# A change to a kernel

A Trainium2 kernel in Tile. Each change is traced through the code before it is run; then its result is given, and at the end why.

## The inputs

From the reference program:

~~~python
D_MODEL = 1024
BATCH = 1
SEQ = 1024
DEPTH = 2
DEC_BATCH = 8
DEC_SEQ = 8
PAST_LEN = 8192
PAGE_SIZE = 128
EPS = 1e-6
N_EVEN = (DEPTH + 1) // 2
N_ODD = DEPTH // 2
D_POOL = D_MODEL // 2
POOL_WINDOWS = (2, 4, 8, 16)
POOL_GROUPS = len(POOL_WINDOWS)
POOL_GC = D_POOL // POOL_GROUPS
POOL_PREV = max(POOL_WINDOWS) - 1
D_CONV = D_MODEL // 2
CONV_W = 3
D_AB_IN = D_POOL + 3 * D_CONV
D_SGU = D_MODEL
SGU_HEADS = 8
SGU_HD = D_SGU // SGU_HEADS
CHUNK = 128
D_FF = 4 * D_MODEL
kernel_name = "hybrid_pool_conv_sgu_decoder_step"
_drawn_inputs = setup_inputs
def setup_inputs(seed: int = 0) -> dict:
    key = jax.random.key(seed)
    ks = jax.random.split(key, 24)
    nrm = lambda k, shape, sc: jax.random.normal(k, shape, jnp.float32) * sc
    gain = lambda k, shape: 1.0 + 0.05 * jax.random.normal(k, shape, jnp.float32)
    return {
        "x_prompt": nrm(ks[0], (BATCH, SEQ, D_MODEL), 1.0),
        "x_sample": nrm(ks[1], (DEC_BATCH, DEC_SEQ, D_MODEL), 1.0),
        "state_pool": nrm(ks[2], (N_EVEN, DEC_BATCH, POOL_PREV, D_POOL), 1.0),
        "state_conv": nrm(ks[3], (N_EVEN, DEC_BATCH, CONV_W - 1, D_CONV), 1.0),
        "g_mix_pre": gain(ks[4], (DEPTH, D_MODEL)),
        "g_mix_post": gain(ks[5], (DEPTH, D_MODEL)),
        "g_ffn_pre": gain(ks[6], (DEPTH, D_MODEL)),
        "g_ffn_post": gain(ks[7], (DEPTH, D_MODEL)),
        "w_in_ab": nrm(ks[8], (N_EVEN, D_MODEL, D_AB_IN), D_MODEL ** -0.5),
        "w_pool_grp": nrm(ks[9], (N_EVEN, POOL_GROUPS, POOL_GC, POOL_GC), POOL_GC ** -0.5),
        "pool_scale": gain(ks[10], (N_EVEN, D_POOL)),
        "conv_w": nrm(ks[11], (N_EVEN, CONV_W, D_CONV), CONV_W ** -0.5),
        "w_out_ab": nrm(ks[12], (N_EVEN, D_POOL + D_CONV, D_MODEL), (D_POOL + D_CONV) ** -0.5),
        "w_uv": nrm(ks[13], (N_ODD, D_MODEL, 2 * D_SGU), D_MODEL ** -0.5),
        "g_v": gain(ks[14], (N_ODD, D_SGU)),
        "w_spatial": nrm(ks[15], (N_ODD, SGU_HEADS, CHUNK, CHUNK), CHUNK ** -0.5),
        "b_spatial": gain(ks[16], (N_ODD, SGU_HEADS, CHUNK)),
        "w_out_c": nrm(ks[17], (N_ODD, D_SGU, D_MODEL), D_SGU ** -0.5),
        "w_up": nrm(ks[18], (DEPTH, D_MODEL, D_FF), D_MODEL ** -0.5),
        "w_down": nrm(ks[19], (DEPTH, D_FF, D_MODEL), D_FF ** -0.5),
    }
def setup_inputs(seed=0):
    import zlib
    import numpy as np
    out = dict(_drawn_inputs(seed))
    spreads = {}
    factors = {}
    for name, (base, spread) in spreads.items():
        noise = np.random.default_rng([zlib.crc32(name.encode()), seed]).standard_normal(out[name].shape)
        drawn = base * np.exp(spread * noise) if base else spread * noise
        out[name] = __import__('jax').numpy.asarray(drawn.astype(out[name].dtype))
    for name, factor in factors.items():
        out[name] = (out[name] * factor).astype(out[name].dtype)
    return out
~~~

## The kernel

This version passes the check below.

~~~python
from collections import deque
from contextlib import ExitStack
import concourse.bass as bass
import concourse.tile as tile
from concourse import mybir
from concourse.masks import make_identity
from concourse._compat import with_exitstack
F32 = mybir.dt.float32
F32R = mybir.dt.float32r
AF = mybir.ActivationFunctionType
ALU = mybir.AluOpType
AX = mybir.AxisListType
P = 128
D = 1024
KT = D // P
EPS = 1e-6
CH = [(0, 384), (384, 384), (768, 320)]
NC = len(CH)
PROMPT2 = 256
NSLOT = 8
E_STEPS = 1
U_STEPS = 7
F_STEPS = 3
WINDOWS = (2, 4, 8, 16)
G_MIX_PRE, G_MIX_POST, G_FFN_PRE, G_FFN_POST, G_V, G_PS, G_CW = 0, 16, 32, 48, 64, 72, 76
class Weights:
    def __init__(self, nc, raw_pool, w_pool):
        self.nc, self.raw_pool, self.w_pool = nc, raw_pool, w_pool
        self.src, self.tiles, self.plan = [], {}, deque()
        self.started = 0
    def add(self, shape, views):
        ids = []
        for v in views:
            ids.append(len(self.src))
            self.src.append((shape, v))
        return ids
    def col(self, w, c0):
        v = w.rearrange("(k p) n -> p k n", p=P)[:, :, c0:c0 + P]
        self.plan.append((4, self.add((4, P), [v[:, 0:4], v[:, 4:8]])))
    def rows(self, w, starts):
        vs = [w[r:r + P, :].rearrange("p (k n) -> p k n", k=KT) for r in starts]
        lo = self.add((4, P), [v[:, 0:4] for v in vs])
        hi = self.add((4, P), [v[:, 4:8] for v in vs])
        for p in zip(lo, hi):
            self.plan.append((4, list(p)))
    def blk(self, w, k0, c0):
        v = w.rearrange("(k p) n -> p k n", p=P)[:, k0:k0 + 4, c0:c0 + 256]
        self.plan.append((2, self.add((2, 256), [v[:, 0:2], v[:, 2:4]])))
    def take(self, k):
        return [self.plan.popleft() for _ in range(k)]
    def prep(self):
        if self.started == len(self.src):
            return
        nc, i = self.nc, self.started
        self.started += 1
        (a, b), v = self.src[i]
        wt = self.w_pool.tile([P, 2, a, b], F32R, name="w", tag="w")
        self.tiles[i] = wt
        raw = self.raw_pool.tile([P, a, b], F32, name="raw", tag="raw")
        nc.sync.dma_start(out=raw, in_=v)
        nc.scalar.copy(out=wt[:, 0], in_=raw)
        nc.vector.tensor_tensor(out=wt[:, 1], in0=raw, in1=wt[:, 0].bitcast(F32), op=ALU.subtract)
    def get(self, piece, k):
        per, ids = piece
        t = self.tiles[ids[k // per]]
        return t[:, 0, k % per, :], t[:, 1, k % per, :]
    def done(self, piece, half=None):
        for s in (0, 1) if half is None else (half,):
            del self.tiles[piece[1][s]]
            self.prep()
@with_exitstack
def decoder_step(ctx: ExitStack, tc: tile.TileContext, I, O):
    nc = tc.nc
    (y_prompt, y_sample, npool_p, npool_s, nconv_p, nconv_s, nv_s) = O
    const = ctx.enter_context(tc.tile_pool(name="const", bufs=1))
    h_pool = ctx.enter_context(tc.tile_pool(name="h", bufs=1))
    a_pool = ctx.enter_context(tc.tile_pool(name="acc", bufs=1))
    x_pool = ctx.enter_context(tc.tile_pool(name="x", bufs=1))
    f_pool = ctx.enter_context(tc.tile_pool(name="f", bufs=3))
    w_pool = ctx.enter_context(tc.tile_pool(name="w", bufs=NSLOT))
    raw_pool = ctx.enter_context(tc.tile_pool(name="raw", bufs=3))
    rb_pool = ctx.enter_context(tc.tile_pool(name="rb", bufs=1))
    mix_pool = ctx.enter_context(tc.tile_pool(name="mix", bufs=1))
    bh_pool = ctx.enter_context(tc.tile_pool(name="bh", bufs=3))
    tmp_pool = ctx.enter_context(tc.tile_pool(name="tmp", bufs=5))
    sm = ctx.enter_context(tc.tile_pool(name="sm", bufs=2))
    ps_pool = ctx.enter_context(tc.tile_pool(name="ps", bufs=6, space=bass.MemoryType.PSUM))
    aux_pool = ctx.enter_context(tc.tile_pool(name="aux", bufs=2, space=bass.MemoryType.PSUM))
    dram = ctx.enter_context(tc.tile_pool(name="dram", bufs=1, space=bass.MemoryType.DRAM))
    W = Weights(nc, raw_pool, w_pool)
    def psum():
        return ps_pool.tile([P, 512], F32, name="ps", tag="ps")
    def aux():
        return aux_pool.tile([P, 512], F32, name="aux", tag="aux")
    def tmp():
        return tmp_pool.tile([P, 384], F32, name="tmp", tag="tmp")
    def fslot(c, dtype=F32R):
        return f_pool.tile([P, 2, CH[c][1]], dtype, name=f"f{c}", tag=f"f{c}")
    bg = deque()
    def pump(k):
        while k > 0 and bg:
            try:
                next(bg[0])
                k -= 1
            except StopIteration:
                bg.popleft()
    def drain():
        while bg:
            pump(1)
    ident = const.tile([P, P], F32, name="ident")
    make_identity(nc, ident)
    fold = const.tile([P, P], F32, name="fold")
    nc.vector.memset(fold, 0.0)
    for a in range(-3, 4):
        nc.gpsimd.affine_select(out=fold, in_=fold, pattern=[[-1, P]], compare_op=ALU.not_equal,
                                fill=1.0 / D, base=32 * a, channel_multiplier=1)
    eps_t = const.tile([P, 1], F32, name="eps_t")
    nc.vector.memset(eps_t, EPS)
    rc = const.tile([P, 4, 16], F32, name="rc")
    for i, w in enumerate(WINDOWS):
        nc.vector.memset(rc[:, i, :], 1.0 / w)
        for t in range(w - 1):
            nc.vector.memset(rc[:, i, t:t + 1], 1.0 / (t + 1))
    stage = [a_pool.tile([P, 3 if c < 2 else 2, D], F32, name=f"st{c}", tag=f"acc{c}") for c in range(NC)]
    stage_s = h_pool.tile([P, D], F32, name="st_s", tag="hl2")
    def staged(c, j):
        return stage_s[0:64] if (c, j) == (2, 2) else stage[c][:, j]
    def load_tokens(c, js=(0, 1, 2)):
        for j in js:
            r = CH[c][0] + j * P
            src = I["x_sample"].rearrange("b t d -> (b t) d") if (c, j) == (2, 2) else I["x_prompt"][0, r:r + P, :]
            nc.sync.dma_start(out=staged(c, j), in_=src)
    warm = const.tile([P, 1], F32, name="warm")
    nc.scalar.activation(out=warm, in_=eps_t, func=AF.Sqrt)
    load_tokens(0, [0])
    gin = tmp_pool.tile([P, P], F32, name="gin", tag="tmp")
    for q, (nm, o, r, v) in enumerate((
        ("g_mix_pre", G_MIX_PRE, 16, "l (k p) -> (l k) p"),
        ("g_mix_post", G_MIX_POST, 16, "l (k p) -> (l k) p"),
        ("g_ffn_pre", G_FFN_PRE, 16, "l (k p) -> (l k) p"),
        ("g_ffn_post", G_FFN_POST, 16, "l (k p) -> (l k) p"),
        ("g_v", G_V, 8, "l (k p) -> (l k) p"),
        ("pool_scale", G_PS, 4, "l (k p) -> (l k) p"),
        ("conv_w", G_CW, 12, "l w (k p) -> (l w k) p"),
    )):
        nc.sync.dma_start(out=gin[o:o + r, :], in_=I[nm].rearrange(v, p=P))
        if q in (2, 5):
            load_tokens(0, [1 + q // 3])
    gp = aux()
    nc.tensor.transpose(gp[:, 0:88], gin[0:88, :], ident[0:88, 0:88])
    gains = const.tile([P, 88], F32, name="gains")
    nc.vector.tensor_copy(out=gains, in_=gp[:, 0:88])
    def gcol(j):
        return gains[:, j:j + 1]
    w_in, w_out = I["w_in_ab"][0], I["w_out_ab"][0]
    U_, X_, B_, C_ = 0, 512, 1024, 1536
    for i in range(4):
        for o in (C_, X_, U_) if i == 0 else (U_, C_, X_):
            W.col(w_in, o + i * P)
        if 0 < i < 3:
            W.rows(w_out, [(i - 1) * P, 512 + (i - 1) * P])
        W.col(w_in, B_ + i * P)
    W.rows(w_out, [2 * P, 512 + 2 * P, 3 * P, 512 + 3 * P])
    FFN_PLAN = [("U", [0, 1, 2, 3]), ("D", [0, 1]), ("U", [4]), ("D", [2, 3])]
    for b in range(2, 14):
        FFN_PLAN += [("U", [2 * b + 1, 2 * b + 2]), ("D", [2 * b, 2 * b + 1])]
    FFN_PLAN += [("U", [29, 30, 31]), ("E", [28, 29, 30, 31])]
    SGU_PLAN = [("U", [0, 1, 2]), ("D", [0, 1]), ("U", [3, 4]), ("D", [2, 3]), ("U", [5, 6, 7]), ("E", [4, 5, 6, 7])]
    def list_plan(plan, wu, wd):
        for kind, ts_ in plan:
            if kind == "U":
                for j in ts_:
                    W.col(wu, j * P)
            else:
                W.rows(wd, [j * P for j in ts_])
    list_plan(FFN_PLAN, I["w_up"][0], I["w_down"][0])
    for cb in range(4):
        for kh in range(2):
            W.blk(I["w_uv"][0], kh * 4, D + cb * 256)
    list_plan(SGU_PLAN, I["w_uv"][0], I["w_out_c"][0])
    list_plan(FFN_PLAN, I["w_up"][1], I["w_down"][1])
    take = W.take
    for _ in range(3):
        W.prep()
    load_tokens(1)
    for _ in range(NSLOT - 3):
        W.prep()
    load_tokens(2)
    def mm3(out, terms):
        last = len(terms) - 1
        for j, (lh, ll, rh, rl) in enumerate(terms):
            nc.tensor.matmul(out, lhsT=lh, rhs=rh, start=(j == 0), stop=False)
            nc.tensor.matmul(out, lhsT=lh, rhs=rl, start=False, stop=False)
            nc.tensor.matmul(out, lhsT=ll, rhs=rh, start=False, stop=(j == last))
    X, H, RB, ACC, VTOK = {}, {}, {}, {}, {}
    def up_unit(p, c):
        n = CH[c][1]
        h = H[c]
        ps = psum()
        mm3(ps[:, 0:n], [W.get(p, k) + (h[0][:, k, :], h[1][:, k, :]) for k in range(KT)])
        return ps[:, 0:n]
    def rsqrt_small(src, n):
        v = sm.tile([P, n], F32, name="v", tag="v")
        y = sm.tile([P, n], F32, name="y", tag="y")
        t = sm.tile([P, n], F32, name="t", tag="t")
        nc.scalar.activation(out=y, in_=src, func=AF.Sqrt, bias=eps_t)
        nc.vector.tensor_scalar(out=v, in0=src, scalar1=EPS, scalar2=None, op0=ALU.add)
        nc.vector.reciprocal(out=y, in_=y)
        nc.vector.tensor_tensor(out=t, in0=v, in1=y, op=ALU.mult)
        nc.vector.tensor_tensor(out=t, in0=t, in1=y, op=ALU.mult)
        nc.vector.tensor_scalar(out=t, in0=t, scalar1=-0.5, scalar2=1.5, op0=ALU.mult, op1=ALU.add)
        nc.vector.tensor_tensor(out=y, in0=t, in1=y, op=ALU.mult)
        return v, y
    def rstat(ss, n, out, vtok=None, rtok=None):
        nb = n // 32
        tr = tmp()
        nc.vector.transpose(out=tr[:, 0:n], in_=ss[:, 0:n])
        red = sm.tile([P, 12], F32, name="red", tag="red")
        nc.vector.reduce_sum(out=red[:, 0:nb], in_=tr[:, 0:n].rearrange("p (b f) -> p b f", f=32), axis=AX.X)
        yield
        ap = aux()
        nc.tensor.matmul(ap[:, 0:nb], lhsT=fold, rhs=red[:, 0:nb], start=True, stop=True)
        v, y = rsqrt_small(ap[:, 0:nb], nb)
        yield
        if out is not None:
            nc.vector.transpose(out=out, in_=y.unsqueeze(2).broadcast_to([P, nb, 32]))
        for dst, src, last in ((vtok, v, 192), (rtok, y, 256)):
            if dst is None:
                continue
            for a in range(4):
                q = slice(32 * a, 32 * a + 32)
                if nb == 12:
                    nc.vector.tensor_copy(out=dst[q, 0:3], in_=src[q, a:12:4])
                else:
                    nc.vector.tensor_copy(out=dst[q, 0:2], in_=src[q, a:8:4])
                    b = last // 32 + a
                    if b < nb:
                        nc.vector.tensor_copy(out=dst[q, 2:3], in_=src[q, b:b + 1])
        yield
    def sq_add(m, src, ss, n):
        if m == 0:
            nc.scalar.activation(out=ss[:, 0:n], in_=src, func=AF.Square)
        else:
            t = tmp()
            nc.scalar.activation(out=t[:, 0:n], in_=src, func=AF.Square)
            nc.gpsimd.tensor_tensor(out=ss[:, 0:n], in0=ss[:, 0:n], in1=t[:, 0:n], op=ALU.add)
    def pre_tile(c, m, g, ss, src=None):
        n, x, h = CH[c][1], X[c][:, m, :], H[c]
        v = x if src is None else src
        nc.scalar.activation(out=h[0][:, m, :], in_=v, func=AF.Copy, scale=gcol(g + m))
        nc.vector.scalar_tensor_tensor(out=h[1][:, m, :], in0=v, scalar=gcol(g + m),
                                       in1=h[0][:, m, :].bitcast(F32), op0=ALU.mult, op1=ALU.subtract)
        if src is not None:
            (nc.scalar.copy if m % 2 else nc.vector.tensor_copy)(out=x, in_=src)
        if ss is not None:
            sq_add(m, x, ss, n)
    xd = [dram.tile([P, KT * n], F32, name=f"xd{c}") for c, (off, n) in enumerate(CH)]
    def pre_end(c, ss, spill, vtok):
        n = CH[c][1]
        if spill:
            nc.scalar.dma_start(out=xd[c], in_=X[c].rearrange("p k n -> p (k n)"))
        RB[c] = rb_pool.tile([P, n], F32, name=f"rb{c}", tag=f"rb{c}")
        if vtok:
            VTOK[c] = const.tile([P, 3], F32, name=f"vtok{c}", tag=f"vt{c}")
        yield from rstat(ss, n, RB[c], VTOK[c] if vtok else None)
    def new_h(c):
        shape = [P, KT, CH[c][1]]
        H[c] = (h_pool.tile(shape, F32R, name=f"hh{c}", tag=f"hh{c}"), h_pool.tile(shape, F32R, name=f"hl{c}", tag=f"hl{c}"))
    def reload_x(c):
        n = CH[c][1]
        X[c] = x_pool.tile([P, KT, n], F32, name=f"x{c}", tag=f"x{c}")
        nc.sync.dma_start(out=X[c].rearrange("p k n -> p (k n)"), in_=xd[c])
    def boundary(c, ss1, gpost, gpre, spill, vtok):
        n, x, acc = CH[c][1], X[c], ACC[c]
        rt = fslot(c, F32)
        rb1, ss2 = rt[:, 0, :], rt[:, 1, :]
        yield from rstat(ss1, n, rb1)
        new_h(c)
        def scale(m):
            eng = nc.gpsimd if m % 2 else nc.vector
            eng.tensor_tensor(out=acc[:, m, :], in0=acc[:, m, :], in1=rb1, op=ALU.mult)
        scale(1)
        scale(0)
        for m in range(KT):
            if m % 2 == 0 and m + 3 < KT:
                scale(m + 3)
            if m % 2 == 1 and m + 1 < KT:
                scale(m + 1)
            nc.vector.scalar_tensor_tensor(out=x[:, m, :], in0=acc[:, m, :], scalar=gcol(gpost + m),
                                           in1=x[:, m, :], op0=ALU.mult, op1=ALU.add)
            pre_tile(c, m, gpre, ss2)
            yield
        yield from pre_end(c, ss2, spill, vtok)
    OT = {}
    def out_tiles(c):
        n, x = CH[c][1], X[c]
        ot = h_pool.tile([P, 3 if c < 2 else 2, D], F32, name=f"ot{c}", tag=f"hl{c}")
        OT[c] = [ot[:, j] for j in range(3 if c < 2 else 2)]
        if c == 2:
            OT[c].append(w_pool.tile([P, D], F32, name="ot_s", tag="w")[0:64])
        for j, o in enumerate(OT[c]):
            r = o.shape[0]
            for g in range(2):
                ps = psum()
                for q in range(4):
                    nc.tensor.transpose(ps[0:r, q * P:(q + 1) * P], x[:, g * 4 + q, j * P:j * P + r], ident)
                nc.scalar.copy(out=o[:, g * 512:(g + 1) * 512], in_=ps[0:r, :])
                yield
    def final(c, ss1, gpost):
        off, n = CH[c]
        acc = ACC[c]
        for m in range(KT):
            nc.scalar.activation(out=acc[:, m, :], in_=acc[:, m, :], func=AF.Copy, scale=gcol(gpost + m))
            yield
        rtok = const.tile([P, 3], F32, name=f"rtok{c}", tag=f"vt{c}")
        yield from rstat(ss1, n, None, None, rtok)
        for j, o in enumerate(OT[c]):
            r = o.shape[0]
            for g in range(2):
                ps = psum()
                for q in range(4):
                    nc.tensor.transpose(ps[0:r, q * P:(q + 1) * P], acc[:, g * 4 + q, j * P:j * P + r], ident)
                oh = o[:, g * 512:(g + 1) * 512]
                nc.vector.scalar_tensor_tensor(out=oh, in0=ps[0:r, :], scalar=rtok[0:r, j:j + 1], in1=oh,
                                               op0=ALU.mult, op1=ALU.add)
                cols = slice(g * 512, (g + 1) * 512)
                if r == P:
                    dst = y_prompt[0, off + j * P:off + (j + 1) * P, cols]
                else:
                    dst = y_sample.rearrange("b t d -> (b t) d")[:, cols]
                nc.sync.dma_start(out=dst, in_=oh)
                yield
    def down_unit(c, ws, fs, first, ss1=None, steps=0):
        n, acc = CH[c][1], ACC[c]
        for m in range(KT):
            ps = psum()
            mm3(ps[:, 0:n], [W.get(p, m) + (f[:, 0, :], f[:, 1, :]) for p, f in zip(ws, fs)])
            if first:
                nc.scalar.copy(out=acc[:, m, :], in_=ps[:, 0:n])
            else:
                nc.vector.tensor_tensor(out=acc[:, m, :], in0=ps[:, 0:n], in1=acc[:, m, :], op=ALU.add)
            if ss1 is not None:
                sq_add(m, acc[:, m, :], ss1, n)
            if c == NC - 1 and m % 4 == 3:
                for p in ws:
                    W.done(p, m // 4)
            pump(steps)
    def split_f(c, src, f=None):
        f = fslot(c) if f is None else f
        nc.scalar.copy(out=f[:, 0, :], in_=src)
        nc.vector.tensor_tensor(out=f[:, 1, :], in0=src, in1=f[:, 0, :].bitcast(F32), op=ALU.subtract)
        return f
    def spare(c, where):
        shape = [P, 2, CH[c][1]]
        if where == "h":
            return h_pool.tile(shape, F32R, name=f"fh{c}", tag=f"hh{c}")
        if c < 2:
            return a_pool.tile(shape, F32R, name=f"fa{c}", tag=f"acc{c + 1}")
        return mix_pool.tile(shape, F32R, name="fm", tag="mixa")
    def new_acc(c):
        ACC[c] = a_pool.tile([P, KT, CH[c][1]], F32, name=f"acc{c}", tag=f"acc{c}")
    def last_block(ws, fs, gpost, gpre, spill=False, vtok=False):
        for c in range(NC):
            ss1 = tmp()
            down_unit(c, ws, [f[c] for f in fs], False, ss1, E_STEPS if gpre is not None else F_STEPS)
            bg.append(boundary(c, ss1, gpost, gpre, spill, vtok) if gpre is not None else final(c, ss1, gpost))
    def up_down(plan, evac, lead_in, gpost, gpre, spill, vtok, before_last=None):
        fs = {}
        for q, (kind, js) in enumerate(plan):
            ws = take(len(js))
            if kind == "U":
                pairs = list(zip(js, ws))
                spared = plan[-2][1][-1]
                if q == 0 and lead_in:
                    order = [(j, w, c) for c in range(NC) for j, w in pairs]
                else:
                    order = [(j, w, c) for j, w in pairs for c in range(NC)]
                for j, w, c in order:
                    f = None
                    if q == 0 and lead_in:
                        if j == 0:
                            while len(bg) > NC - 1 - c:
                                pump(1)
                            f = spare(c, "acc")
                    if j == spared:
                        f = spare(c, "h")
                    fs.setdefault(j, {})[c] = evac(j, c, w, f)
                    if c == NC - 1:
                        W.done(w)
                    pump(U_STEPS)
                if q == 0:
                    drain()
            elif kind == "D":
                first = js[0] == 0
                for c in range(NC):
                    if first:
                        new_acc(c)
                    down_unit(c, ws, [fs[j][c] for j in js], first)
                for j in js:
                    fs.pop(j)
            else:
                if before_last:
                    before_last()
                if gpre is None:
                    for c in range(NC):
                        bg.append(out_tiles(c))
                last_block(ws, [fs.pop(j) for j in js], gpost, gpre, spill, vtok)
    def begin(c):
        off, n = CH[c]
        X[c] = x_pool.tile([P, KT, n], F32, name=f"x{c}", tag=f"x{c}")
        ss = tmp()
        direct = c == 0
        if direct:
            new_h(c)
        def turn(ps, j, m):
            v = staged(c, j)[:, m * P:(m + 1) * P]
            r = v.shape[0]
            nc.tensor.transpose(ps[:, j * P:j * P + r], v, ident[0:r, 0:r])
        if direct:
            pss = [psum() if m < 6 else aux() for m in range(KT)]
            for j in range(3):
                for m in range(KT):
                    turn(pss[m], j, m)
            for m in range(KT):
                pre_tile(c, m, G_MIX_PRE, None, pss[m][:, 0:n])
            for m in range(KT):
                sq_add(m, X[c][:, m, :], ss, n)
        else:
            for m in range(KT):
                ps = aux()
                for j in range(3):
                    turn(ps, j, m)
                (nc.scalar.copy if m % 2 else nc.vector.tensor_copy)(out=X[c][:, m, :], in_=ps[:, 0:n])
                yield
        if not direct:
            new_h(c)
            for m in range(KT):
                pre_tile(c, m, G_MIX_PRE, ss)
                yield
        yield from pre_end(c, ss, True, False)
    for c in range(NC):
        bg.append(begin(c))
    while len(bg) > 2:
        pump(1)
    grp_raw = raw_pool.tile([P, 4, P], F32, name="grp_raw", tag="raw")
    nc.sync.dma_start(out=grp_raw, in_=I["w_pool_grp"][0].rearrange("g c d -> c g d"))
    grp = mix_pool.tile([P, 2, 4, P], F32R, name="grp", tag="mixa")
    nc.scalar.copy(out=grp[:, 0], in_=grp_raw)
    nc.vector.tensor_tensor(out=grp[:, 1], in0=grp_raw, in1=grp[:, 0].bitcast(F32), op=ALU.subtract)
    nc.scalar.dma_start(out=npool_s[0, :, 0:7, :], in_=I["state_pool"][0, :, 8:15, :])
    work = {}
    WU, WSA, WSB, WGC, WZ, WT, WY = 0, 400, 800, 1200, 1584, 1970, 2354
    W2U, W2SA, W2SB, W2GC, W2Z, W2T, W2Y = 0, 336, 672, 1008, 1328, 1650, 1970
    W2S = 2290
    class Work:
        def __init__(self, c):
            n = CH[c][1]
            t = x_pool.tile([P, 3072], F32, name=f"work{c}", tag=f"x{c}")
            o = (WU, WSA, WSB, WGC, WZ, WT, WY) if c < 2 else (W2U, W2SA, W2SB, W2GC, W2Z, W2T, W2Y)
            sizes = (16 + n, 16 + n, 16 + n, n, 2 + n, n, n)
            self.u, self.sa, self.sb, self.gc, self.z, self.t, self.y = [
                t[:, a:a + s] for a, s in zip(o, sizes)]
            if c == 2:
                self.us = t[:, W2S:W2S + 184].rearrange("p (b r) -> p b r", b=8)
                self.ssa = t[:, W2S + 184:W2S + 368].rearrange("p (b r) -> p b r", b=8)
                self.ssb = t[:, W2S + 368:W2S + 552].rearrange("p (b r) -> p b r", b=8)
                self.zs = t[:, W2S + 552:W2S + 632].rearrange("p (b r) -> p b r", b=8)
                self.zl = t[:, W2S + 632:W2S + 664]
    tt, stt, ts = nc.vector.tensor_tensor, nc.vector.scalar_tensor_tensor, nc.vector.tensor_scalar
    def lead(c, i):
        return CH[c][1] if c < 2 else PROMPT2
    def do_gc(i, c, p):
        wk = work[c]
        ps = up_unit(p, c)
        tt(out=wk.gc, in0=ps, in1=RB[c], op=ALU.mult)
    def do_xb(i, c, p):
        wk = work[c]
        n, nl = CH[c][1], lead(c, i)
        ps = up_unit(p, c)
        tt(out=wk.t, in0=ps, in1=RB[c], op=ALU.mult)
        tt(out=wk.z[:, 2:2 + n], in0=wk.t, in1=wk.gc, op=ALU.mult)
        if c == 0:
            nc.vector.memset(wk.z[:, 0:2], 0.0)
        else:
            nc.vector.tensor_copy(out=wk.z[:, 0:2], in_=work[c - 1].z[:, 384:386])
        cw = [gcol(G_CW + 4 * q + i) for q in range(3)]
        def conv(dst, z, s):
            ts(out=dst, in0=z(0), scalar1=cw[0], scalar2=None, op0=ALU.mult)
            stt(out=dst, in0=z(1), scalar=cw[1], in1=dst, op0=ALU.mult, op1=ALU.add)
            stt(out=dst, in0=z(2), scalar=cw[2], in1=dst, op0=ALU.mult, op1=ALU.add)
        if c == 2:
            zn = wk.z[:, 2 + nl:2 + n].rearrange("p (b r) -> p b r", b=8)
            sc = bh_pool.tile([P, P], F32, name="sc", tag="bh")
            nc.sync.dma_start(out=sc[0:16, :], in_=I["state_conv"][0, :, :, i * P:(i + 1) * P])
            ap = aux()
            nc.tensor.transpose(ap[:, 0:16], sc[0:16, :], ident[0:16, 0:16])
            nc.vector.tensor_copy(out=wk.zs[:, :, 0:2], in_=ap[:, 0:16].rearrange("p (b r) -> p b r", b=8))
            nc.vector.tensor_copy(out=wk.zs[:, :, 2:10], in_=zn)
            nc.vector.memset(wk.zl, 0.0)
            nc.vector.tensor_copy(out=wk.zl[:, 0:2], in_=wk.z[:, nl:nl + 2])
            nc.vector.tensor_copy(out=wk.zl[:, 2:18].rearrange("p (b r) -> p b r", b=8), in_=wk.zs[:, :, 8:10])
        conv(wk.t[:, 0:nl], lambda q: wk.z[:, q:q + nl], nl)
        if c == 2:
            conv(wk.t[:, nl:n].rearrange("p (b r) -> p b r", b=8), lambda q: wk.zs[:, :, q:q + 8], 64)
            ap = aux()
            nc.tensor.transpose(ap[0:32, 0:P], wk.zl, ident)
            zo = tmp()
            nc.vector.tensor_copy(out=zo[0:32, 0:P], in_=ap[0:32, 0:P])
            nc.scalar.dma_start(out=nconv_p[0, 0, :, i * P:(i + 1) * P], in_=zo[0:2, 0:P])
            nc.scalar.dma_start(out=nconv_s[0, :, :, i * P:(i + 1) * P], in_=zo[2:18, 0:P])
    def do_u(i, c, p):
        wk = work[c]
        n, nl, w = CH[c][1], lead(c, i), WINDOWS[i]
        ps = up_unit(p, c)
        tt(out=wk.u[:, 16:16 + n], in0=ps, in1=RB[c], op=ALU.mult)
        if c == 0:
            nc.vector.memset(wk.u[:, 0:16], 0.0)
        else:
            nc.vector.tensor_copy(out=wk.u[:, 0:16], in_=work[c - 1].u[:, 384:400])
        if c == 2:
            sp = bh_pool.tile([P, P], F32, name="sp", tag="bh")
            nc.sync.dma_start(out=sp[0:120, :],
                              in_=I["state_pool"].rearrange("a b r d -> (a b r) d")[:, i * P:(i + 1) * P])
            ap = aux()
            nc.tensor.transpose(ap[:, 0:120], sp[0:120, :], ident[0:120, 0:120])
            nc.vector.tensor_copy(out=wk.us[:, :, 0:15], in_=ap[:, 0:120].rearrange("p (b r) -> p b r", b=8))
            nc.vector.tensor_copy(out=wk.us[:, :, 15:23],
                                  in_=wk.u[:, 16 + nl:16 + n].rearrange("p (b r) -> p b r", b=8))
        def sums(src, bufs, at, total):
            cur, step, q = src, 1, 0
            while step < w:
                dst = bufs[q]
                a = 2 * step - 1
                tt(out=at(dst, a, total), in0=at(cur, a, total), in1=at(cur, a - step, total - step), op=ALU.add)
                cur, step, q = dst, step * 2, 1 - q
            return cur, bufs[q]
        flat = lambda v, a, b: v[:, a:b]
        cube = lambda v, a, b: v[:, :, a:b]
        s, d = sums(wk.u, (wk.sa, wk.sb), flat, 16 + nl)
        a0 = 0
        if c == 0:
            a0 = 16
            tt(out=d[:, 0:16], in0=s[:, 16:32], in1=rc[:, i, :], op=ALU.mult)
            tt(out=d[:, 0:16], in0=d[:, 0:16], in1=wk.u[:, 16:32], op=ALU.subtract)
        stt(out=d[:, a0:nl], in0=s[:, 16 + a0:16 + nl], scalar=1.0 / w, in1=wk.u[:, 16 + a0:16 + nl],
            op0=ALU.mult, op1=ALU.subtract)
        if c == 2:
            s2, _ = sums(wk.us, (wk.ssa, wk.ssb), cube, 23)
            stt(out=d[:, nl:n].rearrange("p (b r) -> p b r", b=8), in0=s2[:, :, 15:23], scalar=1.0 / w,
                in1=wk.us[:, :, 15:23], op0=ALU.mult, op1=ALU.subtract)
            ap = aux()
            nc.tensor.transpose(ap[:, 0:P], wk.u[:, 16 + 192:16 + 320], ident)
            uo = tmp()
            nc.scalar.copy(out=uo[:, 0:P], in_=ap[:, 0:P])
            nc.scalar.dma_start(out=npool_p[0, 0, :, i * P:(i + 1) * P], in_=uo[49:64, 0:P])
            nc.scalar.dma_start(out=npool_s[0, :, 7:15, i * P:(i + 1) * P], in_=uo[64:128, 0:P])
        return split_f(c, d[:, 0:n])
    def do_grp(i, c, f):
        n = CH[c][1]
        ps = psum()[:, 0:n]
        mm3(ps, [(grp[:, 0, i, :], grp[:, 1, i, :], f[:, 0, :], f[:, 1, :])])
        ya = fslot(c)
        nc.scalar.activation(out=ya[:, 0, :], in_=ps, func=AF.Copy, scale=gcol(G_PS + i))
        stt(out=ya[:, 1, :], in0=ps, scalar=gcol(G_PS + i), in1=ya[:, 0, :].bitcast(F32),
            op0=ALU.mult, op1=ALU.subtract)
        return ya
    def do_gb(i, c, p, f=None):
        wk = work[c]
        ps = up_unit(p, c)
        tt(out=wk.y, in0=ps, in1=RB[c], op=ALU.mult)
        tt(out=wk.y, in0=wk.y, in1=wk.t, op=ALU.mult)
        return split_f(c, wk.y, f)
    ya, yb, df = {}, {}, {}
    ws = take(4)
    for c in range(NC):
        while len(bg) > NC - 1 - c:
            pump(1)
        work[c] = Work(c)
        do_gc(0, c, ws[0])
        pump(U_STEPS)
        do_xb(0, c, ws[1])
        pump(U_STEPS)
        df.setdefault(0, {})[c] = do_u(0, c, ws[2])
        pump(U_STEPS)
        yb.setdefault(0, {})[c] = do_gb(0, c, ws[3])
        pump(U_STEPS)
    for p in ws:
        W.done(p)
    drain()
    for c in range(NC):
        ya.setdefault(0, {})[c] = do_grp(0, c, df[0][c])
        new_acc(c)
    for i in range(1, 4):
        ws = take(3)
        for c in range(NC):
            work[c] = Work(c)
            df.setdefault(i, {})[c] = do_u(i, c, ws[0])
        W.done(ws[0])
        for fn, w in ((do_gc, ws[1]), (do_xb, ws[2])):
            for c in range(NC):
                fn(i, c, w)
            W.done(w)
        if i < 3:
            ws = take(2)
            for c in range(NC):
                down_unit(c, ws, [ya[i - 1][c], yb[i - 1][c]], i == 1)
        for c in range(NC):
            ya.setdefault(i, {})[c] = do_grp(i, c, df[i][c])
        w = take(1)[0]
        for c in range(NC):
            yb.setdefault(i, {})[c] = do_gb(i, c, w, spare(c, "h") if i == 3 else None)
        W.done(w)
    for c in range(NC):
        reload_x(c)
    last_block(take(4), [ya[2], yb[2], ya[3], yb[3]], G_MIX_POST, G_FFN_PRE)
    def ffn(layer, gpre, spill, vtok):
        def evac(j, c, p, f):
            n = CH[c][1]
            ps = up_unit(p, c)
            t = tmp()[:, 0:n]
            stt(out=t, in0=ps, scalar=0.0, in1=RB[c], op0=ALU.max, op1=ALU.mult)
            nc.scalar.activation(out=t, in_=t, func=AF.Square)
            return split_f(c, t, f)
        up_down(FFN_PLAN, evac, True, G_FFN_POST + 8 * layer, gpre, spill, vtok)
    ffn(0, G_MIX_PRE + 8, True, True)
    V, VSS = {}, {}
    def v_unit(cb, c, j, ws):
        t0 = j * P if not (c == 2 and j == 2) else 192
        h = H[c]
        ps = psum()[:, 0:256]
        terms = []
        for q, p in enumerate(ws):
            for k in range(4):
                kk = q * 4 + k
                terms.append((h[0][:, kk, t0:t0 + P], h[1][:, kk, t0:t0 + P]) + W.get(p, k))
        mm3(ps, terms)
        nc.vector.tensor_copy(out=V[c][:, j, cb * 256:(cb + 1) * 256], in_=ps)
        sq = tmp()
        nc.scalar.activation(out=sq[:, 0:256], in_=ps, func=AF.Square, accum_out=VSS[c][:, j, cb:cb + 1])
    def v_norm(c):
        ss = sm.tile([P, 3], F32, name="vss", tag="vss")
        nc.vector.reduce_sum(out=ss, in_=VSS[c], axis=AX.X)
        ve = sm.tile([P, 3], F32, name="ve", tag="ve")
        ts(out=ve, in0=VTOK[c], scalar1=EPS, scalar2=-EPS, op0=ALU.mult, op1=ALU.add)
        ts(out=ss, in0=ss, scalar1=1.0 / D, scalar2=None, op0=ALU.mult)
        tt(out=ss, in0=ss, in1=ve, op=ALU.add)
        _, rv = rsqrt_small(ss, 3)
        for j in range(3):
            ts(out=V[c][:, j, :], in0=V[c][:, j, :], scalar1=rv[:, j:j + 1], scalar2=None, op0=ALU.mult)
        if c == 2:
            for g in range(2):
                gv = fslot(0, F32).rearrange("p a n -> p (a n)")[:, 0:512]
                nc.sync.dma_start(out=gv, in_=I["g_v"][:, g * 512:(g + 1) * 512].broadcast_to([P, 512]))
                o = fslot(1, F32).rearrange("p a n -> p (a n)")[:, 0:512]
                tt(out=o[64:128, :], in0=V[c][64:128, 2, g * 512:(g + 1) * 512], in1=gv[64:128, :], op=ALU.mult)
                nc.scalar.dma_start(out=nv_s[0].rearrange("b t d -> (b t) d")[:, g * 512:(g + 1) * 512],
                                    in_=o[64:128, :])
    ws = take(4)
    for c in range(NC):
        while len(bg) > NC - 1 - c:
            pump(1)
        V[c] = x_pool.tile([P, 3, D], F32, name=f"v{c}", tag=f"x{c}")
        VSS[c] = const.tile([P, 3, 4], F32, name=f"vss{c}")
        for cb in range(2):
            for j in range(3):
                v_unit(cb, c, j, ws[2 * cb:2 * cb + 2])
                pump(4)
            if c == NC - 1:
                W.done(ws[2 * cb])
                W.done(ws[2 * cb + 1])
    drain()
    wT = mix_pool.tile([P, 8, P], F32, name="wT", tag="mixa")
    for g in range(2):
        r = raw_pool.tile([P, 4, P], F32, name="sp_raw", tag="raw")
        nc.sync.dma_start(out=r, in_=I["w_spatial"][0, g * 4:(g + 1) * 4].rearrange("h t s -> t h s"))
        nc.gpsimd.affine_select(out=r, in_=r, pattern=[[0, 4], [-1, P]], compare_op=ALU.is_ge,
                                fill=0.0, base=0, channel_multiplier=1)
        ap = aux()
        for q in range(4):
            nc.tensor.transpose(ap[:, q * P:(q + 1) * P], r[:, q, :], ident)
        nc.vector.tensor_copy(out=wT[:, g * 4:(g + 1) * 4, :], in_=ap.rearrange("p (h t) -> p h t", h=4))
    sel = bh_pool.tile([P, P], F32, name="sel", tag="bh")
    nc.vector.memset(sel[0:8, :], 0.0)
    for a in range(8):
        nc.gpsimd.affine_select(out=sel[0:8, :], in_=sel[0:8, :], pattern=[[-1, P]], compare_op=ALU.not_equal,
                                fill=1.0, base=64 + 8 * a, channel_multiplier=1)
    mk = bh_pool.tile([P, P], F32, name="mk", tag="bh")
    nc.vector.memset(mk[:, 0:8], 1.0)
    nc.gpsimd.affine_select(out=mk[:, 0:8], in_=mk[:, 0:8], pattern=[[-8, 8]], compare_op=ALU.is_ge,
                            fill=0.0, base=-64, channel_multiplier=1)
    nc.gpsimd.affine_select(out=mk[:, 0:8], in_=mk[:, 0:8], pattern=[[8, 8]], compare_op=ALU.is_ge,
                            fill=0.0, base=64 + 7, channel_multiplier=-1)
    blk = mix_pool.tile([P, 8, 8, 8], F32, name="blk", tag="mixb")
    ap = aux()
    nc.tensor.matmul(ap[:, 0:64].rearrange("p (h t) -> p h t", h=8), lhsT=sel[0:8, :], rhs=wT[0:8, :, 0:8],
                     start=True, stop=True)
    tt(out=blk, in0=ap[:, 0:64].rearrange("p (h t) -> p h t", h=8).unsqueeze(2).broadcast_to([P, 8, 8, 8]),
       in1=mk[:, 0:8].unsqueeze(1).unsqueeze(3).broadcast_to([P, 8, 8, 8]), op=ALU.mult)
    for cb in (2, 3):
        ws = take(2)
        for c in range(NC):
            for j in range(3):
                v_unit(cb, c, j, ws)
            if cb == 3:
                v_norm(c)
        for p in ws:
            W.done(p)
    bh = {}
    def sgu(hd, c, p, f):
        n = CH[c][1]
        if c == 0:
            bh[hd] = bh_pool.tile([P, P], F32, name="bh", tag="bh")
            nc.sync.dma_start(out=bh[hd], in_=I["b_spatial"][0, hd:hd + 1, :].broadcast_to([P, P]))
        ps = up_unit(p, c)
        ap = aux()
        cols = slice(hd * P, (hd + 1) * P)
        full = 3 if c < 2 else 2
        for j in range(full):
            nc.tensor.matmul(ap[:, j * P:(j + 1) * P], lhsT=V[c][:, j, cols], rhs=wT[:, hd, :], start=True, stop=True)
        if c == 2:
            nc.tensor.matmul(ap[:, 256:320], lhsT=V[c][:, 2, cols], rhs=blk[:, hd].rearrange("p b t -> p (b t)"),
                             start=True, stop=True)
        sv = tmp()[:, 0:n]
        nl = full * P
        stt(out=sv[:, 0:nl].rearrange("p (j t) -> p j t", t=P), in0=ap[:, 0:nl].rearrange("p (j t) -> p j t", t=P),
            scalar=gcol(G_V + hd), in1=bh[hd].unsqueeze(1).broadcast_to([P, full, P]), op0=ALU.mult, op1=ALU.add)
        if c == 2:
            stt(out=sv[:, 256:320].rearrange("p (b t) -> p b t", t=8),
                in0=ap[:, 256:320].rearrange("p (b t) -> p b t", t=8), scalar=gcol(G_V + hd),
                in1=bh[hd][:, 0:8].unsqueeze(1).broadcast_to([P, 8, 8]), op0=ALU.mult, op1=ALU.add)
        t = tmp()[:, 0:n]
        tt(out=t, in0=ps, in1=RB[c], op=ALU.mult)
        tt(out=t, in0=t, in1=sv, op=ALU.mult)
        return split_f(c, t, f)
    def back():
        for c in range(NC):
            reload_x(c)
    up_down(SGU_PLAN, sgu, False, G_MIX_POST + 8, G_FFN_PRE + 8, False, False, back)
    ffn(1, None, False, False)
    drain()
    assert not W.plan
_INS = ['x_prompt', 'x_sample', 'state_pool', 'state_conv', 'g_mix_pre', 'g_mix_post', 'g_ffn_pre', 'g_ffn_post',
        'w_in_ab', 'w_pool_grp', 'pool_scale', 'conv_w', 'w_out_ab', 'w_uv', 'g_v', 'w_spatial', 'b_spatial',
        'w_out_c', 'w_up', 'w_down']
_OUTS = [((1, 1024, 1024), 'float32'), ((8, 8, 1024), 'float32'), ((1, 1, 15, 512), 'float32'),
         ((1, 8, 15, 512), 'float32'), ((1, 1, 2, 512), 'float32'), ((1, 8, 2, 512), 'float32'),
         ((1, 8, 8, 1024), 'float32')]
def kernel(**inputs):
    import numpy as _np
    import concourse.bacc as _bacc
    import concourse.tile as _tile
    from concourse import mybir as _mybir
    from concourse.bass_utils import run_bass_kernel_spmd as _run
    nc = _bacc.Bacc("TRN2", target_bir_lowering=False, num_devices=1, dynamic_dma_scratch_size=512)
    arrays, ins, outs = {}, {}, []
    for name in _INS:
        a = _np.ascontiguousarray(inputs[name])
        arrays[f"in_{name}_dram"] = a
        ins[name] = nc.dram_tensor(f"in_{name}_dram", a.shape, _mybir.dt.from_np(a.dtype), kind="ExternalInput").ap()
    for i, (shape, dtype) in enumerate(_OUTS):
        dt = _mybir.dt.from_np(_np.dtype(dtype))
        outs.append(nc.dram_tensor(f"out_{i}_dram", shape, dt, kind="ExternalOutput").ap())
    with _tile.TileContext(nc) as tc:
        decoder_step(tc, ins, outs)
    r = _run(nc, [arrays], core_ids=[0])
    return tuple(r.results[0][f"out_{i}_dram"] for i in range(len(_OUTS)))
~~~

## The check

Each version is built for the chip and then run in the instruction-level simulator with its race detector on. The run must end, and the outputs must be finite and agree with the reference within bounds. A version can fail by a data race, a semaphore race, a deadlock, NaN or inf, wrong values, a read of memory that it has not written, or a refusal by the build. The simulator fills memory that was never written with NaN and refuses most reads of bytes that still belong to an earlier tile. Tile gives a tile its slot at its first write; tiles of one tag take their slots in the order in which the code first writes them, while other ready work may be reordered; a deadlock over slots is found when the kernel is built.

## Change 1, to the kernel above

~~~diff
--- before.py
+++ after.py
@@ -19,8 +19,10 @@
 PROMPT2 = 256
 NSLOT = 8
 E_STEPS = 1
+FOLD_GAP = 3
 U_STEPS = 7
 F_STEPS = 3
+G_STEPS = 3
 WINDOWS = (2, 4, 8, 16)
 G_MIX_PRE, G_MIX_POST, G_FFN_PRE, G_FFN_POST, G_V, G_PS, G_CW = 0, 16, 32, 48, 64, 72, 76
 class Weights:
@@ -46,6 +48,9 @@
     def blk(self, w, k0, c0):
         v = w.rearrange("(k p) n -> p k n", p=P)[:, k0:k0 + 4, c0:c0 + 256]
         self.plan.append((2, self.add((2, 256), [v[:, 0:2], v[:, 2:4]])))
+    def down(self, w, k0, nk, m):
+        v = w.rearrange("(k p) n -> p k n", p=P)[:, k0:k0 + nk, m * P:(m + 1) * P]
+        self.plan.append((4, self.add((4, P), [v[:, q:q + 4] for q in range(0, nk, 4)])))
     def take(self, k):
         return [self.plan.popleft() for _ in range(k)]
     def prep(self):
@@ -65,7 +70,7 @@
         t = self.tiles[ids[k // per]]
         return t[:, 0, k % per, :], t[:, 1, k % per, :]
     def done(self, piece, half=None):
-        for s in (0, 1) if half is None else (half,):
+        for s in range(len(piece[1])) if half is None else (half,):
             del self.tiles[piece[1][s]]
             self.prep()
 @with_exitstack
@@ -161,10 +166,9 @@
             W.rows(w_out, [(i - 1) * P, 512 + (i - 1) * P])
         W.col(w_in, B_ + i * P)
     W.rows(w_out, [2 * P, 512 + 2 * P, 3 * P, 512 + 3 * P])
-    FFN_PLAN = [("U", [0, 1, 2, 3]), ("D", [0, 1]), ("U", [4]), ("D", [2, 3])]
-    for b in range(2, 14):
-        FFN_PLAN += [("U", [2 * b + 1, 2 * b + 2]), ("D", [2 * b, 2 * b + 1])]
-    FFN_PLAN += [("U", [29, 30, 31]), ("E", [28, 29, 30, 31])]
+    UNITS = ["x", "hh", "hl", "x", "hh", "x", "hh", "hl"]
+    GROUPS = [[0], [1, 2], [3], [4], [5], [6, 7]]
+    NFF = 32
     SGU_PLAN = [("U", [0, 1, 2]), ("D", [0, 1]), ("U", [3, 4]), ("D", [2, 3]), ("U", [5, 6, 7]), ("E", [4, 5, 6, 7])]
     def list_plan(plan, wu, wd):
         for kind, ts_ in plan:
@@ -173,12 +177,19 @@
                     W.col(wu, j * P)
             else:
                 W.rows(wd, [j * P for j in ts_])
-    list_plan(FFN_PLAN, I["w_up"][0], I["w_down"][0])
+    def list_ffn(wu, wd):
+        for j in range(NFF):
+            W.col(wu, j * P)
+        for g in GROUPS:
+            for _ in range(NC if g is GROUPS[-1] else 1):
+                for m in range(KT):
+                    W.down(wd, 4 * g[0], 4 * len(g), m)
+    list_ffn(I["w_up"][0], I["w_down"][0])
     for cb in range(4):
         for kh in range(2):
             W.blk(I["w_uv"][0], kh * 4, D + cb * 256)
     list_plan(SGU_PLAN, I["w_uv"][0], I["w_out_c"][0])
-    list_plan(FFN_PLAN, I["w_up"][1], I["w_down"][1])
+    list_ffn(I["w_up"][1], I["w_down"][1])
     take = W.take
     for _ in range(3):
         W.prep()
@@ -193,6 +204,13 @@
             nc.tensor.matmul(out, lhsT=lh, rhs=rl, start=False, stop=False)
             nc.tensor.matmul(out, lhsT=ll, rhs=rh, start=False, stop=(j == last))
     X, H, RB, ACC, VTOK = {}, {}, {}, {}, {}
+    READY = {}
+    def until_ready(c):
+        while len(bg) > NC - c or not READY.get(c):
+            pump(1)
+    def until_normed(c):
+        while len(bg) > NC - 1 - c:
+            pump(1)
     def up_unit(p, c):
         n = CH[c][1]
         h = H[c]
@@ -217,7 +235,8 @@
         nc.vector.transpose(out=tr[:, 0:n], in_=ss[:, 0:n])
         red = sm.tile([P, 12], F32, name="red", tag="red")
         nc.vector.reduce_sum(out=red[:, 0:nb], in_=tr[:, 0:n].rearrange("p (b f) -> p b f", f=32), axis=AX.X)
-        yield
+        for _ in range(FOLD_GAP):
+            yield
         ap = aux()
         nc.tensor.matmul(ap[:, 0:nb], lhsT=fold, rhs=red[:, 0:nb], start=True, stop=True)
         v, y = rsqrt_small(ap[:, 0:nb], nb)
@@ -257,6 +276,7 @@
     xd = [dram.tile([P, KT * n], F32, name=f"xd{c}") for c, (off, n) in enumerate(CH)]
     def pre_end(c, ss, spill, vtok):
         n = CH[c][1]
+        READY[c] = True
         if spill:
             nc.scalar.dma_start(out=xd[c], in_=X[c].rearrange("p k n -> p (k n)"))
         RB[c] = rb_pool.tile([P, n], F32, name=f"rb{c}", tag=f"rb{c}")
@@ -359,10 +379,12 @@
         return mix_pool.tile(shape, F32R, name="fm", tag="mixa")
     def new_acc(c):
         ACC[c] = a_pool.tile([P, KT, CH[c][1]], F32, name=f"acc{c}", tag=f"acc{c}")
+    fd = [dram.tile([P, NFF, n], F32, name=f"fd{c}") for c, (off, n) in enumerate(CH)]
     def last_block(ws, fs, gpost, gpre, spill=False, vtok=False):
         for c in range(NC):
             ss1 = tmp()
             down_unit(c, ws, [f[c] for f in fs], False, ss1, E_STEPS if gpre is not None else F_STEPS)
+            READY[c] = False
             bg.append(boundary(c, ss1, gpost, gpre, spill, vtok) if gpre is not None else final(c, ss1, gpost))
     def up_down(plan, evac, lead_in, gpost, gpre, spill, vtok, before_last=None):
         fs = {}
@@ -440,8 +462,6 @@
         yield from pre_end(c, ss, True, False)
     for c in range(NC):
         bg.append(begin(c))
-    while len(bg) > 2:
-        pump(1)
     grp_raw = raw_pool.tile([P, 4, P], F32, name="grp_raw", tag="raw")
     nc.sync.dma_start(out=grp_raw, in_=I["w_pool_grp"][0].rearrange("g c d -> c g d"))
     grp = mix_pool.tile([P, 2, 4, P], F32R, name="grp", tag="mixa")
@@ -469,9 +489,11 @@
     tt, stt, ts = nc.vector.tensor_tensor, nc.vector.scalar_tensor_tensor, nc.vector.tensor_scalar
     def lead(c, i):
         return CH[c][1] if c < 2 else PROMPT2
-    def do_gc(i, c, p):
+    def do_gc(i, c, p, normed=True):
         wk = work[c]
         ps = up_unit(p, c)
+        if not normed:
+            until_normed(c)
         tt(out=wk.gc, in0=ps, in1=RB[c], op=ALU.mult)
     def do_xb(i, c, p):
         wk = work[c]
@@ -573,10 +595,9 @@
     ya, yb, df = {}, {}, {}
     ws = take(4)
     for c in range(NC):
-        while len(bg) > NC - 1 - c:
-            pump(1)
+        until_ready(c)
         work[c] = Work(c)
-        do_gc(0, c, ws[0])
+        do_gc(0, c, ws[0], False)
         pump(U_STEPS)
         do_xb(0, c, ws[1])
         pump(U_STEPS)
@@ -612,16 +633,94 @@
         W.done(w)
     for c in range(NC):
         reload_x(c)
-    last_block(take(4), [ya[2], yb[2], ya[3], yb[3]], G_MIX_POST, G_FFN_PRE)
+    last_block(take(4), [ya[2], yb[2], ya[3], yb[3]], G_MIX_POST, G_FFN_PRE, True)
     def ffn(layer, gpre, spill, vtok):
-        def evac(j, c, p, f):
+        gpost = G_FFN_POST + 8 * layer
+        st = {}
+        def hidden(j, c, ps):
             n = CH[c][1]
-            ps = up_unit(p, c)
             t = tmp()[:, 0:n]
             stt(out=t, in0=ps, scalar=0.0, in1=RB[c], op0=ALU.max, op1=ALU.mult)
-            nc.scalar.activation(out=t, in_=t, func=AF.Square)
-            return split_f(c, t, f)
-        up_down(FFN_PLAN, evac, True, G_FFN_POST + 8 * layer, gpre, spill, vtok)
+            nc.scalar.activation(out=st[c][:, j % KT, :], in_=t, func=AF.Square)
+            if j % 2:
+                nc.scalar.dma_start(out=fd[c][:, j - 1:j + 1, :], in_=st[c][:, (j - 1) % KT:j % KT + 1, :])
+        lead = take(4)
+        for c in range(NC):
+            until_ready(c)
+            for j, w in enumerate(lead):
+                ps = up_unit(w, c)
+                if j == 0:
+                    until_normed(c)
+                    st[c] = a_pool.tile([P, KT, CH[c][1]], F32, name=f"fs{c}", tag=f"acc{c}")
+                hidden(j, c, ps)
+                if c == NC - 1:
+                    W.done(w)
+                pump(U_STEPS)
+        drain()
+        F = {}
+        def load(u):
+            for c in range(NC):
+                n = CH[c][1]
+                pool = x_pool if UNITS[u] == "x" else h_pool
+                F[u, c] = pool.tile([P, 4, 2, n], F32R, name=f"F{u}_{c}", tag=f"{UNITS[u]}{c}")
+                for q in (0, 2):
+                    nc.gpsimd.dma_start(out=F[u, c][:, q:q + 2, 1, :].bitcast(F32),
+                                        in_=fd[c][:, 4 * u + q:4 * u + q + 2, :])
+        def split(u, c):
+            f = F[u, c]
+            nc.scalar.copy(out=f[:, :, 0, :], in_=f[:, :, 1, :].bitcast(F32))
+            tt(out=f[:, :, 1, :], in0=f[:, :, 1, :].bitcast(F32), in1=f[:, :, 0, :].bitcast(F32), op=ALU.subtract)
+        for j in range(4, NFF):
+            w = take(1)[0]
+            for c in range(NC):
+                hidden(j, c, up_unit(w, c))
+            W.done(w)
+            if j == 8:
+                load(0)
+            if j in (12, 14, 16):
+                split(0, (j - 12) // 2)
+        def products(g, w, m, c):
+            n = CH[c][1]
+            ps = psum()[:, 0:n]
+            mm3(ps, [W.get(w, 4 * i + q) + (F[u, c][:, q, 0, :], F[u, c][:, q, 1, :])
+                     for i, u in enumerate(GROUPS[g]) for q in range(4)])
+            acc = ACC[c]
+            if g == 0:
+                nc.scalar.copy(out=acc[:, m, :], in_=ps)
+            else:
+                tt(out=acc[:, m, :], in0=ps, in1=acc[:, m, :], op=ALU.add)
+        for g in range(len(GROUPS) - 1):
+            for u in GROUPS[g + 1]:
+                load(u)
+            todo = [(u, c) for u in GROUPS[g + 1] for c in range(NC)]
+            for m in range(KT):
+                w = take(1)[0]
+                for c in range(NC):
+                    if g == 0 and m == 0:
+                        new_acc(c)
+                    products(g, w, m, c)
+                W.done(w)
+                left = KT - 1 - m
+                while todo and len(todo) > 2 * left:
+                    split(*todo.pop(0))
+            for u in GROUPS[g]:
+                for c in range(NC):
+                    del F[u, c]
+        for c in range(NC):
+            reload_x(c)
+        if gpre is None:
+            for c in range(NC):
+                bg.append(out_tiles(c))
+        for c in range(NC):
+            n, ss1 = CH[c][1], tmp()
+            for m in range(KT):
+                w = take(1)[0]
+                products(len(GROUPS) - 1, w, m, c)
+                W.done(w)
+                sq_add(m, ACC[c][:, m, :], ss1, n)
+                pump(G_STEPS)
+            READY[c] = False
+            bg.append(boundary(c, ss1, gpost, gpre, spill, vtok) if gpre is not None else final(c, ss1, gpost))
     ffn(0, G_MIX_PRE + 8, True, True)
     V, VSS = {}, {}
     def v_unit(cb, c, j, ws):
@@ -657,8 +756,7 @@
                                     in_=o[64:128, :])
     ws = take(4)
     for c in range(NC):
-        while len(bg) > NC - 1 - c:
-            pump(1)
+        until_ready(c)
         V[c] = x_pool.tile([P, 3, D], F32, name=f"v{c}", tag=f"x{c}")
         VSS[c] = const.tile([P, 3, 4], F32, name=f"vss{c}")
         for cb in range(2):
@@ -735,7 +833,7 @@
     def back():
         for c in range(NC):
             reload_x(c)
-    up_down(SGU_PLAN, sgu, False, G_MIX_POST + 8, G_FFN_PRE + 8, False, False, back)
+    up_down(SGU_PLAN, sgu, False, G_MIX_POST + 8, G_FFN_PRE + 8, True, False, back)
     ffn(1, None, False, False)
     drain()
     assert not W.plan
~~~

### Trace

1. Hunks in diff order.
   - `FOLD_GAP`, `G_STEPS`: pump counts.
   - `down`: one or two `w` tiles of [P,2,4,128] per piece; `done` loops over the piece's length.
   - `FFN_PLAN` becomes `UNITS`, `GROUPS`, `list_ffn`.
   - `READY`, `until_ready`, `until_normed`: a matmul may start before `RB` exists.
   - `rstat` yields three times before the fold matmul; `pre_end` sets `READY`.
   - `fd`: DRAM tiles [P,32,n].
   - `last_block` resets `READY`; the spill flag is now True before both FFNs.
   - `do_gc` waits for its norm after its matmuls.
   - `ffn` is rewritten: `fs{c}` on tags acc{c}, `F` tiles on tags x{c}, hh{c}, hl{c}, a last group per column block, and `out_tiles` queued before it.
   - The SGU lead-in uses `until_ready`.

2. Do the weights come off the plan in the order listed? `list_ffn` gives 32 columns, then 8 pieces for each of five groups, then 3×8 pieces for [6,7]. `ffn` takes 4, then 28 singles, then 8 per g for g=0..4, then 8 per c. These match. First group: k0=0, nk=4, one tile. Group [1,2]: k0=4, nk=8, two tiles, and `W.get(w, 4*i+q)` reaches ids[0] and ids[1]. Last: k0=24, nk=8. `range(len(piece[1]))` frees one or two. The count closes.

3. Do the new tiles fit? `F` is [P,4,2,n], 32n bytes, which is 12288 for n=384 and 10240 for n=320, the same as hh, hl and X. `fs{c}` equals `acc{c}`. `fd` is in DRAM. No slot grows.

4. Does `until_ready(0)` hand over x0 too early in the prologue? `READY[c] = True` and the spill `nc.scalar.dma_start(out=xd[c], in_=X[c]...)` are traced in the same generator step. `rstat` does not read X, so `Work(0)` on tag x0 comes after every use of X[0]. In `do_gc`, `until_normed(c)` runs before `in1=RB[c]`, so the transpose that writes RB is traced first. `H[c]` exists because `new_h` precedes `pre_end`.

5. FFN lead-in. `READY[c] = False` is set before each boundary is appended, and the boundary sets it again, so a stale True cannot pass. `st[c]` on tag acc{c} is created after `until_normed(c)`, when boundary c has finished with `acc`. `hidden` for j=0..31 writes `st[c][:, j % KT, :]`; odd j stores the pair j-1, j: j=1 gives slots 0:2, j=7 gives 6:8, j=31 gives 6:8 into fd 30:32. Reuse at j=8 is a tracked write after the DMA read.

6. Are the `fd` reads behind their writes, and are the slots free? `load(0)` after j=8 reads fd 0:4, stored by j=3. x{c} is free because the boundary now spills (the `True` argument). `split(0, c)` at j=12, 14, 16 covers c=0, 1, 2. Group 0 loads units 1 and 2 into hh and hl, after the last `up_unit`. Group 1 loads unit 3 into x, whose unit 0 was read in group 0. Group 2 loads 4 into hh, group 3 loads 5 into x, group 4 loads 6 into hh and 7 into hl. Each earlier holder's reads are already traced. `todo` is empty at m=7, since left=0 forces the remainder. Writing the low half over the DMA'd value at the same address is an equal-address elementwise subtract and does not shift elements.

7. Operand legality: the DMA from gpsimd goes DRAM to SBUF with F32 on both sides, no cast; `split` uses ScalarE and VectorE in SBUF. The PSUM reads of `products` are one PSUM input each.

8. Last group in layer 0. `boundary(0)` is appended after all eight m of c=0, so `new_h(0)` on hh0 and hl0 follows the last reads of F[6,0] and F[7,0]. That is sound.

9. Last group in layer 1, `gpre is None`. `bg.append(out_tiles(c))` is done before the products, and `pump(G_STEPS)` starts it after m=0 of c=0. `out_tiles(0)` makes `ot = h_pool.tile(..., tag=f"hl{c}")`, that is hl0 with `bufs=1`. Who holds hl0 then? `UNITS[7]` is "hl" and `GROUPS[-1]` is [6,7], so F[7,0] is in hl0 and is read by `products(5, w, m, 0)` for m=0..7. The first write of ot0 must therefore wait for the matmuls of m=7, c=0, which are traced after it.

10. Does that wait alone block, or can other work overtake? A waiting copy is not itself fatal; later ready work may be reordered ahead. The question is what the wait pins. Each step of `out_tiles` takes `ps = psum()`, four transposes, then `nc.scalar.copy(out=o[...], in_=ps...)`. The `ps` tag has six slots. X[0] has been reloaded, so the transposes are ready.
    - m=0: product tile A0, then three transposed tiles T1, T2, T3 from three steps.
    - m=1: product A1, then T4, T5, T6 (j=1 g=1, then j=2 g=0 and g=1). `out_tiles(0)` yields exactly six times.
    - A0 and A1 are evacuated by VectorE into `ACC[0]` and free their slots, which T5 and T6 take.
    - T1..T6 now occupy all six banks, each waiting for a copy into ot0.
    - m=2: A2 needs a `ps` slot. Tiles of one tag are first written in code order, so A2 cannot go ahead of T1..T6, and no slot is free.

11. The ring closes: A2 waits for a `ps` slot; T1..T6 wait for ot0; ot0 waits for the release of F[7,0]; that release waits for the matmuls of A2 to A7. Could the slot of hl0 be freed otherwise? It has one buffer, and F[7,0] is still read at m=2. The old code had no such holder: its `E` block read f tiles, acc, spare hh and weights, and hl{c} was already unused.

12. `ot_s` on tag w: it waits for a later piece's release too, but seven slots remain for pieces of two tiles, so that part alone would turn. It is reached only after the ring above.

13. Weighing. Steps 2 to 8 found order and capacity intact. Step 10's cycle does not depend on timing, since slot order per tag is fixed and the count of pinned banks is exactly six. It is expected when the kernel is built, before any value is computed, so the forecast is a deadlock over slots in layer 1's last group.

Verdict before the run: it deadlocks (chance of passing: 4 in 100).

### Result

The version deadlocked.

~~~text
DeadlockException: Deadlock detected!
Tile ot0_18967 (needed by I-18973, InstTensorCopy from kernel.py::327) is waiting for a slot of tag 'hl0' of pool 'h' (bufs=1); all of that tag's slots are held by F7_0_18526.
Tile ps_19043 (needed by I-19044, InstMatmult from kernel.py::203) is waiting for a slot of tag 'ps' (without tag= or offset=, a tile's tag is its name) of pool 'ps' (bufs=6); all of that tag's slots are held by ps_18968, ps_18974, ps_18980, ps_19025, ps_19031, ps_19037.
Tile w_19069 (needed by I-19072, InstTensorCopy from kernel.py::66) is waiting for a slot of tag 'w' (without tag= or offset=, a tile's tag is its name) of pool 'w' (bufs=8); all of that tag's slots are held by w_18765, w_18812, w_18863, w_18914, w_18956, w_18961, w_19012, w_19017.
Tile raw_19133 (needed by I-19134, InstDMACopy from kernel.py::65) is waiting for a slot of tag 'raw' (without tag= or offset=, a tile's tag is its name) of pool 'raw' (bufs=3); all of that tag's slots are held by raw_19070, raw_19075, raw_19128.
If the tiles on a line above must be live at the same time, raise bufs= for their tag or give some of them another tag.
  line 861, in kernel: with _tile.TileContext(nc) as tc:
~~~

## Trying a fix

Steps 9 to 11 found it: ot0 waits for hl0, held by F7_0, while the six held ps slots keep ps_19043 from its matmul. The repair must queue out_tiles(c) after block c's last product; hh, x and acc are occupied too.

~~~diff
--- before.py
+++ after.py
@@ -709,7 +709,4 @@
         for c in range(NC):
             reload_x(c)
-        if gpre is None:
-            for c in range(NC):
-                bg.append(out_tiles(c))
         for c in range(NC):
             n, ss1 = CH[c][1], tmp()
@@ -721,4 +718,6 @@
                 pump(G_STEPS)
             READY[c] = False
+            if gpre is None:
+                bg.append(out_tiles(c))
             bg.append(boundary(c, ss1, gpost, gpre, spill, vtok) if gpre is not None else final(c, ss1, gpost))
     ffn(0, G_MIX_PRE + 8, True, True)
~~~

Every read of F[7, c] now precedes ot{c} in the code, so hl{c} can be released, and final(c) still follows its out_tiles(c). The w tile ot_s comes after the last weight piece. At most two ss1 tiles stay live among five tmp slots. No tile grows. The remaining risk is a race or refusal that the deadlock hid, such as in the gpsimd loads from fd. Chance of passing: 85 in 100.

The patched version passed the check.

The run confirms that the ring is gone, and no second fault appeared; the patched version was not run on a chip. The patch cures the fault. It gives up the overlap of `out_tiles(0)` with block 0's own products. The cause's "must queue" is too strong: a layer 1 plan whose last group is a single unit on `hh{c}`, so that `hl{c}` is free by then, is another place to mend. With two units in the last group, a new order alone would not do, since `x{c}` is needed for the reloaded X.

## Why change 1 failed

The deciding rule comes from the check's text and the message: a tile waits while all slots of its tag are held, and tiles of one tag are first written in code order. So a later product cannot take a `ps` slot ahead of an earlier transposed tile. Before the change `hl{c}` was idle by then, since its last readers, the up units, came before `E`.

On a chip. The build stops while the instructions are being ordered, so no program exists and nothing reaches a chip.

The trace in hindsight. Steps 9 to 11 decided it, and they hold.

Step 12's view of `ot_s` on tag `w` is settled by neither run. The message names only tiles called w_ in that tag, and the patched version queues `out_tiles(2)` after the last weight piece, so `ot_s` no longer competes with one. The code judged in steps 4 to 8 stands unaltered in the patched version, which passed.

To carry over. When a background generator is queued ahead of a loop and writes into a tag whose slots are all held, check whether that loop still reads the holders, then count how many slots of a tag shared by both the generator pins before the loop's next tile needs one.
